# A change to a kernel

A Trainium2 kernel in raw Bass. Each change is traced through the code before it is run; then its result is given, and at the end why.

## The inputs

From the reference program:

~~~python
D_MODEL = 1024
BATCH = 1
SEQ = 256
DEPTH = 4
N_MIXERS = 3
N_FOX_LAYERS = (DEPTH + 2) // 3
N_HGRN_LAYERS = (DEPTH + 1) // 3
N_CONV_LAYERS = DEPTH // 3
FOX_HEADS = 16
FOX_HEAD_DIM = D_MODEL // FOX_HEADS
FOX_BLOCK = 128
FOX_IN_WIDTH = 3 * D_MODEL + FOX_HEADS
FORGET_BIAS_INIT = 1.0
HGRN_EXPAND = 128
HGRN_HEADS = D_MODEL // HGRN_EXPAND
HGRN_KEY_DIM = HGRN_EXPAND
HGRN_VAL_DIM = D_MODEL // HGRN_HEADS
HGRN_KEY_WIDTH = HGRN_HEADS * HGRN_KEY_DIM
HGRN_VAL_WIDTH = HGRN_HEADS * HGRN_VAL_DIM
HGRN_IN_WIDTH = 2 * HGRN_KEY_WIDTH + 2 * HGRN_VAL_WIDTH
HGRN_CHUNK = 64
CONV_WIDTH = 3
N_GROUPS = 4
EXPERTS_PER_GROUP = 8
N_EXPERTS = N_GROUPS * EXPERTS_PER_GROUP
TOP_K = 2
EXPERT_DIM = 256
DEEPNORM_ALPHA = (2 * DEPTH) ** 0.25
DEEPNORM_BETA = (8 * DEPTH) ** -0.25
LN_EPS = 1e-5
RMS_EPS = 1e-6
kernel_name = 'hybrid_fox_hgrn2_shortconv_hmoe_deepnorm'
_drawn_inputs = setup_inputs
def setup_inputs(seed: int = 0) -> dict:
    key = jax.random.key(seed)
    ks = jax.random.split(key, 22)
    d = D_MODEL
    return {
        'x': _normal(ks[0], (BATCH, SEQ, d), 1.0),
        'ln_mix_g': 1.0 + _normal(ks[1], (DEPTH, d), 0.02),
        'ln_mix_b': _normal(ks[2], (DEPTH, d), 0.02),
        'ln_ffn_g': 1.0 + _normal(ks[3], (DEPTH, d), 0.02),
        'ln_ffn_b': _normal(ks[4], (DEPTH, d), 0.02),
        'fox_w_in': _normal(ks[5], (N_FOX_LAYERS, d, FOX_IN_WIDTH), d ** -0.5),
        'fox_b_f': FORGET_BIAS_INIT + _normal(ks[6], (N_FOX_LAYERS, FOX_HEADS), 0.1),
        'fox_w_out': _normal(ks[7], (N_FOX_LAYERS, d, d), d ** -0.5 * DEEPNORM_BETA),
        'hgrn_w_in': _normal(ks[8], (N_HGRN_LAYERS, d, HGRN_IN_WIDTH), d ** -0.5),
        'hgrn_lb_logits': _normal(ks[9], (DEPTH, HGRN_KEY_WIDTH), 0.1),
        'hgrn_norm_g': 1.0 + _normal(ks[10], (N_HGRN_LAYERS, HGRN_VAL_DIM), 0.02),
        'hgrn_w_out': _normal(ks[11], (N_HGRN_LAYERS, HGRN_VAL_WIDTH, d), HGRN_VAL_WIDTH ** -0.5 * DEEPNORM_BETA),
        'conv_w_in': _normal(ks[12], (N_CONV_LAYERS, d, 3 * d), d ** -0.5),
        'conv_w': _normal(ks[13], (N_CONV_LAYERS, CONV_WIDTH, d), CONV_WIDTH ** -0.5),
        'conv_w_out': _normal(ks[14], (N_CONV_LAYERS, d, d), d ** -0.5 * DEEPNORM_BETA),
        'moe_w_group': _normal(ks[15], (DEPTH, d, N_GROUPS), d ** -0.5),
        'moe_b_group': _normal(ks[16], (DEPTH, N_GROUPS), 0.01),
        'moe_w_expert': _normal(ks[17], (DEPTH, d, N_EXPERTS), d ** -0.5),
        'moe_b_expert': _normal(ks[18], (DEPTH, N_EXPERTS), 0.01),
        'moe_w_gate': _normal(ks[19], (DEPTH, N_EXPERTS, d, EXPERT_DIM), d ** -0.5),
        'moe_w_up': _normal(ks[20], (DEPTH, N_EXPERTS, d, EXPERT_DIM), d ** -0.5),
        'moe_w_down': _normal(ks[21], (DEPTH, N_EXPERTS, EXPERT_DIM, d), EXPERT_DIM ** -0.5 * DEEPNORM_BETA),
    }
def setup_inputs(seed=0):
    import zlib
    import numpy as np
    out = dict(_drawn_inputs(seed))
    spreads = {}
    factors = {'fox_b_f': 3.877,
     'hgrn_lb_logits': 6.402,
     'hgrn_norm_g': 7.12,
     'moe_b_group': 8.0,
     'moe_b_expert': 8.0}
    for name, (base, spread) in spreads.items():
        noise = np.random.default_rng([zlib.crc32(name.encode()), seed]).standard_normal(out[name].shape)
        drawn = base * np.exp(spread * noise) if base else spread * noise
        out[name] = __import__('jax').numpy.asarray(drawn.astype(out[name].dtype))
    for name, factor in factors.items():
        out[name] = (out[name] * factor).astype(out[name].dtype)
    return out
~~~

## The kernel

This version passes the check below. Parts that the changes do not touch are left out, as marked.

~~~python
import math
from contextlib import ExitStack
import numpy as np
import concourse.bass as bass
from concourse import mybir
F32 = mybir.dt.float32
I32 = mybir.dt.int32
ACT = mybir.ActivationFunctionType
ALU = mybir.AluOpType
AX = mybir.AxisListType.X
P = 128
D = 1024
KD = D // P
T = 256
TC = T // P
DEPTH = 4
HEADS, HD = 16, 64
HH, HK = 8, 128
CW = 3
NG, EG = 4, 8
NE = NG * EG
ED = 256
FC = ED // P
HB = 512
NH = D // HB
# ... lines 26 to 35 left out
UNIT = 4096
RING = 6
EARLY = 5
SLOTS = RING + EARLY + 1
# ... lines 40 to 43 left out
KINDS = [layer % 3 for layer in range(DEPTH)]
IN_UNITS = {0: 6, 1: 8, 2: 6}
# ... lines 46 to 51 left out
def slot_plan():
    at, nth, held = {}, {}, [0] * SLOTS
    order = list(range(RING))
    e0, e1, e2, e3, e4, last = range(RING, SLOTS)
    def put(unit, slot):
        held[slot] += 1
        at[unit], nth[unit] = slot, held[slot]
    for l in range(DEPTH):
# ... lines 60 to 68 stand in the diff
    return at, nth
SLOT_OF, NTH = slot_plan()
# ... lines 71 to 75 left out
def constants():
    i, j = np.arange(P)[:, None], np.arange(P)[None, :]
    parts = {
# ... lines 79 to 102 left out
SHARED = KD * T + MIXER_TABLES + KD * (NG + NE)
MOE_SCRATCH = UNIT - SHARED
EARLY_AT = 4960
O_AT = 10240
TABLES_AT = EARLY_AT + EARLY * UNIT - TABLES.shape[1]
AHEAD = 3
LAG, HELD = 4, 5
# ... lines 110 to 116 stand in the diff
        self.of = {"A": 0, "V": 0}
        self.user, self.before = {}, {}
    def add(self, key, bank, drainers):
        self.no[key] = len(self.no) + 1
        self.bank[key], self.drains[key] = bank, []
        for d in drainers:
            self.of[d] += 1
            self.drains[key].append((d, self.of[d]))
        self.before[key] = self.user.get(bank)
        self.user[bank] = key
    def mark(self, name, banks):
        self.before[name] = [self.user[b] for b in banks if b in self.user]
def X_ORDER(j):
    return [(c, half) for half in range(2) for c in range(TC)] if j >= 0 and j % 2 else [(c, half) for c in range(TC) for half in range(2)]
def X_DRAINS(j, c, half):
    return "AV"[c] if j < 0 else ("AA", "VV")[c if j % 2 else half]
def plan():
    f = Fills()
    turn = [0]
    def rot(n, base=0):
        turn[0] += 1
        return base + turn[0] % n
# ... lines 139 to 144 stand in the diff
            if p == 3:
                between()
            f.add((name, l, p), banks[at], drainer)
    transposed_x(-1)
    for l in range(DEPTH):
        kind = KINDS[l]
        if kind == 0:
# ... lines 152 to 158 left out
            for h in range(AHEAD, HEADS + LAG + 2):
                banks = 8 if h < HEADS - 2 else 4
# ... lines 161 to 166 left out
        elif kind == 1:
# ... lines 168 to 189 left out
            for c in range(TC):
                f.add(("sc", l, h, c), c, "V")
            f.add(("dg", l, h), 2, "V")
# ... lines 193 to 211 stand in the diff
    return f
FILLS = plan()
def build(nc, a, out):
    with ExitStack() as ctx:
        def sb(name, shape, dt=F32):
            return ctx.enter_context(nc.sbuf_tensor(name, shape, dt))
        def sem(name):
            return ctx.enter_context(nc.semaphore(name))
# ... lines 220 to 223 left out
        memory = sb("memory", [P, SHARED + EARLY_AT + EARLY * UNIT])
        work = memory[:, SHARED:]
        extra = work[:, O_AT + TC * D:]
# ... lines 227 to 229 left out
        psum = ctx.enter_context(nc.psum_tensor("psum", [P, 8, HB], F32))
# ... lines 231 to 236 left out
        alpha_i, causal, iota, rev = (table(n) for n in ("alpha", "causal", "iota", "rev"))
        def region(t, at, shape):
            n = int(np.prod(shape))
            v = t[:, at:at + n]
            if len(shape) == 1:
                return v
            names = "abcd"[:len(shape)]
            spec = f"p ({' '.join(names)}) -> p {' '.join(names)}"
            return v.rearrange(spec, **{k: s for k, s in zip(names[:-1], shape[:-1])})
        xT = region(memory, 0, [KD, T])
# ... lines 247 to 258 left out
        sm = region(extra, 608, [HELD, 384])
        pT = region(extra, 608 + HELD * 384, [4, 384])
        psums = region(extra, 608 + (HELD + 4) * 384, [HEADS, TC])
# ... lines 262 to 267 stand in the diff
        g23 = region(extra, 10240, [HH, T // 8])
        hgrn_parts = region(extra, 0, [2, KD // 2, HB])
        oT = region(work, 0, [KD, T])
# ... lines 271 to 290 left out
        PADT = T + CW - 1
        zT = region(work, 2048, [KD, PADT])
        yT = region(work, 2048 + KD * PADT, [KD, T])
# ... lines 294 to 299 left out
        rank = region(scratch, 2816, [TC, NE])
# ... lines 301 to 304 left out
        stats = region(small, 0, [TC, 2, 6])
# ... lines 306 to 337 left out
        unit_used, half_ready = sem("unit_used"), sem("half_ready")
        columns_used, columns_ready = sem("columns_used"), sem("columns_ready")
        pair_gathered, pair_ready = sem("pair_gathered"), sem("pair_ready")
        bank_filled = sem("bank_filled")
        drained_by = {"A": sem("drained_act"), "V": sem("drained_dve")}
        x_ready, z_ready = [sem(f"x_ready{c}") for c in range(TC)], sem("z_ready")
        nmr_ready, last_ready = sem("nmr_ready"), sem("last_ready")
        var_ready, seed_ready = sem("var_ready"), sem("seed_ready")
        ones_set = sem("ones_set")
        residual_made = sem("residual_made")
        dve_step, act_step = sem("dve_step"), sem("act_step")
# ... lines 349 to 354 stand in the diff
            sem(n) for n in ("sg_ready", "qd_ready", "kd_ready", "ssq_ready", "on_ready"))
        ssqe_ready, rms_seed = sem("ssqe_ready"), sem("rms_seed")
        on_soon, pool_step = sem("on_soon"), sem("pool_step")
        odd_ready, level_picked = sem("odd_ready"), sem("level_picked")
        products_made, two_ready = sem("products_made"), sem("two_ready")
        pad_set, y_conv = sem("pad_set"), sem("y_conv")
# ... lines 361 to 371 left out
        def filled(key):
            return bank_filled, FILLS.no[key]
        def drained(key, part=-1):
            engine, count = FILLS.drains[key][part]
            return drained_by[engine], count
        def nmr_count(j, c):
            return 3 * (j // 2) + (c + 1 if j % 2 == 0 else TC + 1)
        def bank(key, n=HB, at=0):
            return psum[:, FILLS.bank[key], at:at + n]
        def landed(*unit):
            return unit_in[SLOT_OF[unit]], 16 * NTH[unit]
        def slot(*unit):
            n = SLOT_OF[unit]
            if n == SLOTS - 1:
                return memory[:, 0:UNIT]
            return ring[:, n, :] if n < RING else region(work, EARLY_AT + (n - RING) * UNIT, [UNIT])
        def moe_used(l, v):
            return unit_used, NQ * QU * l + v + 1
# ... lines 390 to 396 stand in the diff
            return filled((name, l, 2 * (m % 2) + 1))
# ... lines 398 to 405 left out
        def _(sp):
# ... lines 407 to 433 left out
            def first_load(l, v):
                s = SLOT_OF["moe", l, v]
                if s == SLOTS - 1:
                    sp.wait_ge(residual_made, l + 1)
                    sp.dma_start(slot("moe", l, v)[:, 0:KD * T], a["units"][MOE_AT[l] + v][:, 0:KD * T]).then_inc(soon_in, 16)
                    sp.wait_ge(*filled(("rank", l)))
# ... lines 440 to 445 stand in the diff
                    sp.wait_ge(*filled(("v", l, 7)))
# ... lines 447 to 453 stand in the diff
                for v in range(NQ * QU):
                    if v < SLOTS:
                        first_load(l, v)
                    else:
                        sp.wait_ge(*moe_used(l, v - SLOTS))
# ... lines 459 to 483 left out
        def _(pool):
# ... lines 485 to 498 left out
            def step(ins):
                steps[0] += 1
                ins.then_inc(pool_step, 1)
                pool.wait_ge(pool_step, steps[0])
# ... lines 503 to 517 left out
            for l in range(DEPTH):
# ... lines 519 to 533 left out
                if kind == 0:
# ... lines 535 to 541 left out
                    for h in range(HEADS):
                        pool.wait_ge(rsum_ready, j * HEADS + h + 1)
                        for c, cols in enumerate((slice(0, P), slice(P, 3 * P))):
                            e = sm[:, h % HELD, cols]
                            ins = nc.gpsimd.tensor_tensor(e, e, rsum[:, h % 4, c:c + 1].to_broadcast([P, cols.stop - cols.start]), ALU.mult)
# ... lines 547 to 578 left out
        def _(pe):
# ... lines 580 to 582 left out
            def free(key):
                before = FILLS.before[key]
                for b in before if isinstance(before, list) else [before] if before else []:
                    for part in range(len(FILLS.drains[b])):
                        pe.wait_ge(*drained(b, part))
# ... lines 588 to 595 left out
            def x_transposes(j, c, half):
                if j < 0:
                    pe.wait_ge(x_in[c], 16)
                else:
                    pe.wait_ge(x_ready[c], 2 * j + (2 if c and j % 2 == 0 else half + 1))
                transposes(("xT", j, c, half), [x[:, c, (4 * half + i) * P:(4 * half + i + 1) * P] for i in range(4)])
# ... lines 602 to 621 left out
            def seven_products(l, n, name, sums, parts, between=None):
                left, right = (slot("mix", l, n + h).rearrange("p (k c) -> p k c", k=KD) for h in range(NH))
                low, high = slice(0, KD // 2), slice(KD // 2, KD)
                s1, s2, s3, s4 = (sums[:, i] for i in range(4))
                operands = {1: (xT[:, low, 0:P], left[:, low]), 2: (xT[:, high, 0:P], left[:, high]),
# ... lines 627 to 633 stand in the diff
                    if between and p == 3:
                        between()
# ... lines 636 to 641 left out
                    tokens, weights = operands[p]
# ... lines 643 to 647 left out
                    last.then_inc(bank_filled, 1)
            def residual(chunks=range(TC)):
                for c in chunks:
                    for k in range(KD):
# ... lines 652 to 677 stand in the diff
                for m in range(2):
                    weights_unit(l, m, "q", 2 * m)
# ... lines 680 to 710 left out
                for h in range(AHEAD, HEADS + LAG + 2):
# ... lines 712 to 721 left out
                    if h >= LAG + 3 and h % 2:
# ... lines 723 to 729 left out
                        for keys in range(TC):
                            for s in range(2):
                                g = 2 * pair + s
                                to = psum[s * HD:(s + 1) * HD, FILLS.bank[key], keys * P:T]
                                last = nc.tensor.matmul(to, v_sb[:, keys, g * HD:(g + 1) * HD], pT[:, g % 4, keys * T:keys * P + T],
# ... lines 735 to 745 stand in the diff
                pe.wait_ge(tables_in, 16 * (l + 1))
                for h in range(NH):
# ... lines 748 to 762 left out
                for h in range(HH + 2):
# ... lines 764 to 803 left out
                    if h >= 2:
# ... lines 805 to 814 left out
                        nc.tensor.matmul(bank(key, P, P), scT[:, g % 2, 1, :], ih[1],
                                         start=False, stop=True).then_inc(bank_filled, 1)
                    if h == HH:
# ... lines 818 to 844 stand in the diff
                        last = nc.tensor.matmul(psum[:, to, (at + i) * P:(at + i + 1) * P], x[:, c, k * P:(k + 1) * P], sel[:, par, c, :],
                                                start=(c == 0), stop=(c == TC - 1))
# ... lines 847 to 977 left out
                        last = nc.tensor.matmul(bank(("logits", l), NG + NE, c * 64), xT[:, k, c * P:(c + 1) * P],
                                                w_router[:, k, :], start=(k == 0), stop=(k == KD - 1))
# ... lines 980 to 1003 left out
        def _(act):
            steps = [0]
            def step(ins):
                steps[0] += 1
                ins.then_inc(act_step, 1)
                act.wait_ge(act_step, steps[0])
            def drain(key, dst, src, func=ACT.Copy, **kw):
                act.wait_ge(*filled(key))
                nc.scalar.activation(dst, src, func, **kw).then_inc(drained_by["A"], 1)
            def scaled(j, k, dst, src):
                return nc.scalar.activation(dst, src, ACT.Identity, scale=affine_t[:, j, 0, k:k + 1], bias=affine_t[:, j, 1, k:k + 1])
            def x_drains(j, chunks):
                for c in chunks:
                    for half in range(2):
                        key = ("xT", j, c, half)
                        if j < 0:
                            drain(key, xT[:, 4 * half:4 * half + 4, 0:P], bank(key).rearrange("p (k t) -> p k t", k=4))
                            continue
                        if X_DRAINS(j, c, half) == "AA":
                            act.wait_ge(*filled(key))
                            for i in range(4):
                                ins = scaled(j, 4 * half + i, xT[:, 4 * half + i, c * P:(c + 1) * P], bank(key, P, i * P))
                                if i % 2:
                                    ins.then_inc(drained_by["A"], 1)
# ... lines 1028 to 1040 left out
            def inverse_roots(of, mid, to, ready, n, done, **kw):
                act.wait_ge(ready, n)
                step(nc.scalar.activation(mid, of, ACT.Ln, **kw))
                nc.scalar.activation(to, mid, ACT.Exp, scale=-0.5).then_inc(done, 1)
            def root(j, c):
                inverse_roots(mv[:, c, 1:2], lnv[:, c:c + 1], rstd[:, c:c + 1], var_ready, TC * j + c + 1, seed_ready, bias=ln_eps)
# ... lines 1047 to 1061 stand in the diff
                if j < 2 * DEPTH - 1:
                    normalised(j, 0, range(NH))
                    x_drains(j, [0])
# ... lines 1065 to 1206 left out
            for l in range(DEPTH):
                if KINDS[l] == 0:
                    attention(l, KINDS[:l].count(0))
                elif KINDS[l] == 1:
# ... lines 1211 to 1217 stand in the diff
                runs = more_path(act, l, runs, experts_more)
# ... lines 1219 to 1221 left out
        def _(dve):
            v = nc.vector
            steps = [0]
            def step(ins):
                steps[0] += 1
                ins.then_inc(dve_step, 1)
                dve.wait_ge(dve_step, steps[0])
            def over(t, n):
                return t.unsqueeze(len(t.shape)).to_broadcast([*t.shape, n])
            def x_drains(j, chunks):
                for c in chunks:
                    for half in range(2):
                        key = ("xT", j, c, half)
                        if j < 0:
                            dve.wait_ge(*filled(key))
                            v.tensor_copy(xT[:, 4 * half:4 * half + 4, P:T],
                                          bank(key).rearrange("p (k t) -> p k t", k=4)).then_inc(drained_by["V"], 1)
                            continue
                        if X_DRAINS(j, c, half) == "VV":
                            dve.wait_ge(*filled(key))
                            for k in range(4 * half, 4 * half + 4):
                                ins = v.tensor_scalar(xT[:, k, c * P:(c + 1) * P], bank(key, P, k % 4 * P), affine_t[:, j, 0, k:k + 1],
                                                      affine_t[:, j, 1, k:k + 1], ALU.mult, ALU.add)
                                if k % 2:
                                    ins.then_inc(drained_by["V"], 1)
            def o_drains(l):
                key = ("oT", l, 1, 1)
                dve.wait_ge(*filled(key))
                v.tensor_copy(oT[:, 4:8, P:T], bank(key).rearrange("p (k t) -> p k t", k=4)).then_inc(drained_by["V"], 1)
            def refine(y, val, tmp):
                step(v.tensor_tensor(tmp, y, y, ALU.mult))
# ... lines 1253 to 1265 stand in the diff
                    step(v.scalar_tensor_tensor(out=tmp, in0=var, scalar=LN_EPS, in1=y, op0=ALU.add, op1=ALU.mult))
                    step(v.scalar_tensor_tensor(out=tmp, in0=tmp, scalar=-0.5, in1=y, op0=ALU.mult, op1=ALU.mult))
                    step(v.scalar_tensor_tensor(out=y, in0=tmp, scalar=1.5, in1=y, op0=ALU.add, op1=ALU.mult))
                def shift(c):
                    v.scalar_tensor_tensor(out=nmr[:, c:c + 1], in0=mv[:, c, 0:1], scalar=-1.0, in1=rstd[:, c:c + 1],
                                           op0=ALU.mult, op1=ALU.mult).then_inc(nmr_ready, 1)
                def normalised(c, halves=range(NH)):
# ... lines 1273 to 1281 stand in the diff
                        statistics(c)
                        for h in range(NH):
                            ins = v.scalar_tensor_tensor(out=x[:, c, h * HB:(h + 1) * HB], in0=z[c][h], scalar=mv[:, c, 0:1],
# ... lines 1285 to 1291 left out
                elif j % 2:
# ... lines 1293 to 1296 left out
                    root(1)
                    normalised(1)
# ... lines 1299 to 1326 stand in the diff
            def blocks(l, n):
                left, right = (slot("mix", l, n + h).rearrange("p (k c) -> p k c", k=KD) for h in range(NH))
# ... lines 1329 to 1350 stand in the diff
                    key = (name, l, p)
                    h, c, copied = {2: (0, 0, 1), 4: (0, 1, 7), 3: (1, 0, 6)}[p]
                    dve.wait_ge(*drained((name, l, copied)))
# ... lines 1354 to 1357 left out
                    v.tensor_tensor(at(h, c), at(h, c), bank(key), ALU.add).then_inc(drained_by["V"], 1)
            def attention(l, j):
# ... lines 1360 to 1371 left out
                for m in range(4):
                    key = ("k", l, m)
                    dve.wait_ge(*filled(key))
                    for s in range(2):
# ... lines 1376 to 1381 stand in the diff
                v.tensor_copy(cum[0:HEADS, 0, :], c16)
                v.tensor_scalar(cum[0:HEADS, 1, :], c16, -1.0, None, ALU.mult).then_inc(drained_by["V"], 1)
# ... lines 1384 to 1397 left out
                        v.tensor_copy(pT[:, g % 4, :], bank(key, 3 * P)).then_inc(drained_by["V"], 1)
# ... lines 1399 to 1402 left out
                        v.tensor_copy(oT[:, pair, :], bank(key, T)).then_inc(drained_by["V"], 1)
# ... lines 1404 to 1427 left out
            def hgrn(l):
# ... lines 1429 to 1467 left out
                for h in range(HH + 2):
# ... lines 1469 to 1493 left out
                    if 1 <= h <= HH:
                        g = h - 1
                        to = scT[:, g % 2, 0:TC, :]
# ... lines 1497 to 1501 left out
                        for i in range(1, NM):
# ... lines 1503 to 1506 left out
                            else:
                                ins.then_inc(drained_by["V"], TC)
# ... lines 1509 to 1514 stand in the diff
                        dve.wait_ge(*filled(key))
# ... lines 1516 to 1525 left out
                refine(y, val, tmp)
# ... lines 1527 to 1534 stand in the diff
                    key = ("h", l, m)
                    two = slice(2 * m, 2 * m + 2)
                    dve.wait_ge(*drained(("c", l, m)))
                    dve.wait_ge(*filled(key))
# ... lines 1539 to 1542 left out
                    for w in range(CW):
                        for k in (2 * m, 2 * m + 1):
# ... lines 1545 to 1547 left out
                            else:
                                ins = v.scalar_tensor_tensor(out=yT[:, k, :], in0=z, scalar=tap, in1=yT[:, k, :],
# ... lines 1550 to 1555 stand in the diff
                        if part == 0:
                            ins = v.tensor_reduce(largest, of, AX, ALU.max)
                        elif part == 1:
                            ins = v.tensor_tensor(ranks, of, over(largest, n), ALU.is_equal)
                        elif part == 2:
                            back = rev[:, 0:n].unsqueeze(1).unsqueeze(1).to_broadcast([P, TC, of.shape[2], n])
                            ins = v.tensor_tensor(ranks, ranks, back, ALU.mult)
                        elif part == 3:
                            ins = v.tensor_reduce(at, ranks, AX, ALU.max)
                        else:
                            ins = v.tensor_tensor(onehot, ranks, over(at, n), ALU.is_equal)
# ... lines 1567 to 1593 left out
                v.tensor_reduce(cmax, bank(key, NE, 2 * NE), AX, ALU.max).then_inc(drained_by["V"], 1)
# ... lines 1595 to 1627 left out
            def experts(l):
# ... lines 1629 to 1633 left out
                             lambda: select(first, i * 2 + (n0 + par + 1), i * (2 * QE) + (par + 1) * QE, 1 - par))
                for par in range(2):
# ... lines 1636 to 1642 stand in the diff
                        n = runs * MORE + w * NQ + q
                        dve.wait_ge(more["shifted"], runs * (NW - 1) + w + 1)
# ... lines 1645 to 1653 left out
            for l in range(DEPTH):
                if KINDS[l] == 0:
                    attention(l, KINDS[:l].count(0))
                elif KINDS[l] == 1:
# ... lines 1658 to 1664 stand in the diff
                dve.wait_ge(more["combined"], runs * MORE + FREE)
                norm(2 * l + 1)
INS = ["x", "ln_ffn_g", "ln_ffn_b", "fox_b_f", "hgrn_lb_logits", "hgrn_norm_g", "conv_w",
       "moe_w_group", "moe_b_group", "moe_w_expert", "moe_b_expert"]
def packed(inputs):
# ... lines 1670 to 1672 left out
    for l in range(DEPTH):
        kind, j = KINDS[l], KINDS[:l].count(KINDS[l])
# ... lines 1675 to 1709 left out
~~~

## The check

Each version is built for the chip and then run in the instruction-level simulator with its race detector on. The run must end, and the outputs must be finite and agree with the reference within bounds. A version can fail by a data race, a semaphore race, a deadlock, NaN or inf, wrong values, a read of memory that it has not written, or a refusal by the build. The simulator fills memory that was never written with NaN and refuses most reads of bytes that still belong to an earlier tile.

## Change 1, to the kernel above

~~~diff
--- before.py
+++ after.py
@@ -60,9 +60,9 @@
         for m in range(MIX_UNITS[KINDS[l]]):
             put(("mix", l, m), order[m % RING])
         r = [order[k] for k in range(RING)]
-        cycle = {0: r[2:] + [e3, e4, e0, e2, e1] + r[:2],
-                 1: r[4:] + r[:2] + [e0, e1, e2, e3, e4] + r[2:4],
-                 2: [e1, e2, e3, e4] + r[2:] + [r[0], e0, r[1]]}[KINDS[l]] + [last]
+        cycle = {0: r[2:] + [e3, e0, e2, e1, e4, r[1], r[0]],
+                 1: r[4:] + r[:2] + [e0, e3, e4, e1, e2, r[3], r[2]],
+                 2: [e2, e3, e4] + r[2:] + [e1, r[1], e0, r[0]]}[KINDS[l]] + [last]
         for v in range(NQ * QU):
             put(("moe", l, v), cycle[v % SLOTS])
         order = [s for s in (cycle * 2)[NQ * QU % SLOTS:][:SLOTS] if s < RING]
@@ -110,7 +110,9 @@
 SOON = 6
 PRODUCTS = ((1, "x", "A"), (2, "w", "V"), (6, "x", "A"), (5, "z", "A"), (4, "v", "V"), (7, "x", "A"), (3, "z", "V"))
 JOINED = [(0, 0), (1, 1), (0, 1), (1, 0)]
+OUT_BANKS = {1: 0, 2: 4, 6: 0, 5: 5, "r": 7, 3: 5, 7: 0, 4: 6}
 SEVEN = [("v", 0), ("fg", 1), ("g", 1), ("i", 1), ("v", 3)]
+SUMS = [("in", 0), ("out", 0), ("in", 1), ("out", 1), ("out", 2), ("in", 3), ("out", 3)]
 class Fills:
     def __init__(self):
         self.no, self.bank, self.drains = {}, {}, {}
@@ -139,6 +141,16 @@
     def transposed_x(j):
         for c, half in X_ORDER(j):
             f.add(("xT", j, c, half), rot(4), X_DRAINS(j, c, half))
+    def out(l, between=lambda: None):
+        for p in (1, 2, 6, 5, "r", 3, 7):
+            f.add(("out", l, p), OUT_BANKS[p], "V" if p in (2, "r", 3) else "A")
+            if p == 1:
+                between()
+        for half in range(2):
+            f.add(("xT", 2 * l, 0, half), 1 + half, X_DRAINS(2 * l, 0, half))
+        f.add(("out", l, 4), OUT_BANKS[4], "V")
+        for half in range(2):
+            f.add(("xT", 2 * l, 1, half), (3, 0)[half], X_DRAINS(2 * l, 1, half))
     def seven(name, l, between=lambda: None):
         banks = {at: rot(8) for at in "xwzv"}
         for p, at, drainer in PRODUCTS:
@@ -193,19 +205,14 @@
             f.add(("pv", l, h - 1), 7, "V")
             for c in range(TC):
                 f.add(("oT", l, c, 0), 6 - 3 * c, "A")
-            f.mark(("z banks", l, 0), range(4, 6))
             f.add(("pv", l, h), 1, "V")
-            f.mark(("z banks", l, 1), range(6, 8))
-            for c in range(TC):
-                f.add(("oT", l, c, 1), 2 + c, "AV"[c])
         else:
             for name, drainer in (("b", "A"), ("c", "A"), ("h", "V")):
                 for m in range(4):
                     f.add((name, l, m), rot(8), drainer)
-        f.mark(("z banks", l), range(4, 8))
-        transposed_x(2 * l)
-        f.add(("logits", l), rot(4), "V")
-        f.add(("rank", l), rot(4), "V")
+        out(l, lambda: [f.add(("oT", l, c, 1), 2 + c, "AV"[c]) for c in range(TC)] if kind == 1 else None)
+        f.add(("logits", l), 1, "V")
+        f.add(("rank", l), 2, "V")
         f.mark(("moe banks", l), range(4))
         if l < DEPTH - 1:
             transposed_x(2 * l + 1)
@@ -262,6 +269,10 @@
         nmax = region(extra, 640 + (HELD + 4) * 384, [HELD, TC])
         rsum = region(extra, 656 + (HELD + 4) * 384, [4, TC])
         fox_parts = region(work, EARLY_AT + (EARLY - 2) * UNIT, [2, KD // 2, HB])
+        out_sums = {k: region(work, 0 if k == 2 else 2048, [4, KD // 2, P]) for k in range(3)}
+        out_parts = {0: region(work, EARLY_AT + (EARLY - 1) * UNIT, [2, KD // 2, HB]),
+                     1: region(extra, 0, [2, KD // 2, HB]),
+                     2: region(work, EARLY_AT + UNIT, [2, KD // 2, HB])}
         hgrn_sums = region(extra, 7168, [4, KD // 2, P])
         g45 = region(extra, 9216, [HH, T // 8, 2])
         g3 = region(extra, 9728, [HH, T // 8, 2])
@@ -349,6 +360,7 @@
         lfz_ready, lfe_ready, lf_ready = sem("lfz_ready"), sem("lfe_ready"), sem("lf_ready")
         p_ready, rsum_ready, p_normal = sem("p_ready"), sem("rsum_ready"), sem("p_normal")
         sums_ready, parts_ready, gate_ready = sem("sums_ready"), sem("parts_ready"), sem("gate_ready")
+        out_parts_ready = sem("out_parts_ready")
         fg_ready, log_ready = sem("fg_ready"), sem("log_ready")
         lbx_ready, lbe_ready, diag_ready = sem("lbx_ready"), sem("lbe_ready"), sem("diag_ready")
         sg_ready, qd_ready, kd_ready, ssq_ready, on_ready = (
@@ -390,7 +402,7 @@
         def mix_used(l, m):
             kind = KINDS[l]
             if m >= IN_UNITS[kind]:
-                return (half_ready, 2 * l + 1) if m == IN_UNITS[kind] else (z_ready, TC * (2 * l + 1))
+                return filled(("out", l, 4 if m == IN_UNITS[kind] else 7))
             name = {0: "qqkkvv", 1: "ffqqggii", 2: "bbcchh"}[kind][m]
             if name in "vig" or (kind == 1 and name == "f"):
                 return filled((("fg" if name == "f" else name), l, 3 if m % 2 else 4))
@@ -440,6 +452,8 @@
                     sp.dma_start(slot("moe", l, v)[:, KD * T:], a["units"][MOE_AT[l] + v][:, KD * T:]).then_inc(unit_in[s], 16)
                 elif s < RING:
                     sp.wait_ge(*mix_used(l, [m for m in range(MIX_UNITS[KINDS[l]]) if SLOT_OF["mix", l, m] == s][-1]))
+                elif s == RING + {0: 4, 1: 1, 2: 1}[KINDS[l]] or KINDS[l] == 1 and s == RING + 2:
+                    sp.wait_ge(*filled(("out", l, 5)))
                 elif KINDS[l] == 1:
                     sp.wait_ge(*filled(("oT", l, TC - 1, 1)))
                 elif KINDS[l] == 0 and s == RING + EARLY - 2:
@@ -447,7 +461,7 @@
                 elif KINDS[l] == 0 and s <= RING + 2:
                     sp.wait_ge(*filled(("O", l, HEADS // 2 - 1)))
                 elif KINDS[l] == 2 and s == RING:
-                    sp.wait_ge(z_ready, TC * (2 * l + 1))
+                    sp.wait_ge(*filled(("out", l, 4)))
                 elif l:
                     sp.wait_ge(*moe_used(l - 1, NQ * QU - 1))
             def experts(l):
@@ -627,7 +641,7 @@
                             6: (s2, parts[:, 1]), 5: (s1, parts[:, 0]), 4: (xT[:, high, P:T], left[:, high]),
                             7: (s3, right[:, low]), 3: (s4, right[:, high])}
                 needs = {6: (2, 2), 5: (2, 2), 4: (2, 4), 7: (3, 4), 3: (4, 4)}
-                part_count, sum_count = 4 * SEVEN.index((name, l)), 4 * [j for j in range(DEPTH) if KINDS[j] < 2].index(l)
+                part_count, sum_count = 4 * SEVEN.index((name, l)), 4 * SUMS.index(("in", l))
                 pe.wait_ge(*landed("mix", l, n))
                 for p, at, _ in PRODUCTS:
                     key = (name, l, p)
@@ -652,26 +666,51 @@
                         last = nc.tensor.matmul(psum[:, 4 + NH * c + k // 4, k % 4 * P:(k % 4 + 1) * P], xT[:, k, c * P:(c + 1) * P], alpha_i,
                                                 start=(k % 4 == 0), stop=False, skip_group_check=True)
                 return last
-            def output_projection(l, lhs, between=None, pairs=False):
-                for h in range(NH):
-                    n = IN_UNITS[KINDS[l]] + h
-                    pe.wait_ge(*landed("mix", l, n))
-                    w = slot("mix", l, n).rearrange("p (k c) -> p k c", k=KD)
-                    for part in [range(KD // 2), range(KD // 2, KD)] if between and h == 0 else [range(KD)]:
-                        if between and h == 0 and part[0]:
-                            between()
-                        for c in range(TC):
-                            for k in part:
-                                if (h, c) == (NH - 1, TC - 1) and k >= KD - 3 and k < KD - 1:
-                                    x_transposes(2 * l, 0, k - (KD - 3))
-                                if pairs and (h, c) == (0, 0):
-                                    pe.wait_ge(*drained(("O", l, k)))
-                                last = nc.tensor.matmul(psum[:, 4 + NH * c + h, :], lhs[:, k, c * P:(c + 1) * P], w[:, k, :],
-                                                        start=False, stop=(k == KD - 1), skip_group_check=True)
-                            if h == NH - 1:
-                                last.then_inc(z_ready, 1)
-                    if h == 0:
-                        last.then_inc(half_ready, 1)
+            def out_residual(l, p, c, h, start=True):
+                for i in range(KD // 2):
+                    k = KD // 2 * h + i
+                    last = nc.tensor.matmul(bank(("out", l, p), P, i * P), xT[:, k, c * P:(c + 1) * P], alpha_i,
+                                            start=start and i == 0, stop=(p == "r" and i == KD // 2 - 1), skip_group_check=True)
+                return last
+            def output_projection(l, lhs, lhs_wait, between=None):
+                n = IN_UNITS[KINDS[l]]
+                left, right = (slot("mix", l, n + h).rearrange("p (k c) -> p k c", k=KD) for h in range(NH))
+                low, high = slice(0, KD // 2), slice(KD // 2, KD)
+                sums, parts = out_sums[KINDS[l]], out_parts[KINDS[l]]
+                part_count, sum_count = 4 * l, 4 * SUMS.index(("out", l))
+                def product(p, tokens, weights, begins, halfway=None):
+                    for k in range(KD // 2):
+                        if halfway and k >= KD // 2 - 2:
+                            halfway(k - (KD // 2 - 2))
+                        if p in (1, 2):
+                            lhs_wait(KD // 2 * (p - 1) + k)
+                        last = nc.tensor.matmul(bank(("out", l, p)), tokens[:, k, :], weights[:, k, :],
+                                                start=(begins and k == 0), stop=(k == KD // 2 - 1), skip_group_check=True)
+                    last.then_inc(bank_filled, 1)
+                pe.wait_ge(*landed("mix", l, n))
+                free(("out", l, 1))
+                product(1, lhs[:, low, 0:P], left[:, low], True)
+                if between:
+                    between()
+                product(2, lhs[:, high, 0:P], left[:, high], False)
+                pe.wait_ge(sums_ready, sum_count + 2)
+                pe.wait_ge(out_parts_ready, part_count + 2)
+                free(("out", l, 6))
+                product(6, sums[:, 1], parts[:, 1], False)
+                free(("out", l, 5))
+                product(5, sums[:, 0], parts[:, 0], True)
+                free(("out", l, "r"))
+                out_residual(l, "r", 1, 1).then_inc(bank_filled, 1)
+                free(("out", l, 3))
+                out_residual(l, 3, 0, 1, False)
+                pe.wait_ge(*landed("mix", l, n + 1))
+                pe.wait_ge(sums_ready, sum_count + 4)
+                product(3, sums[:, 3], right[:, high], False)
+                free(("out", l, 7))
+                pe.wait_ge(out_parts_ready, part_count + 3)
+                product(7, sums[:, 2], right[:, low], False)
+                pe.wait_ge(out_parts_ready, part_count + 4)
+                product(4, lhs[:, high, P:T], left[:, high], False, lambda half: x_transposes(2 * l, 0, half))
             def o_transposes(l, c, half):
                 transposes(("oT", l, c, half), [o_sb[:, c, (4 * half + i) * P:(4 * half + i + 1) * P] for i in range(4)])
             def attention(l, j):
@@ -735,11 +774,12 @@
                                                         start=(keys == 0), stop=(keys == TC - 1), skip_group_check=True)
                         last.then_inc(bank_filled, 1)
                     if h == HEADS + 1:
-                        free(("z banks", l))
-                        residual([0])
+                        free(("out", l, 2))
+                        out_residual(l, 2, 0, 0)
                     if h == HEADS + 3:
-                        residual([1])
-                output_projection(l, oT, pairs=True)
+                        free(("out", l, 4))
+                        out_residual(l, 4, 1, 0)
+                output_projection(l, oT, lambda k: pe.wait_ge(*drained(("O", l, k))))
             def hgrn(l):
                 seven_products(l, 0, "fg", hgrn_sums, hgrn_parts)
                 pe.wait_ge(diag_ready, 1)
@@ -818,27 +858,25 @@
                         for c in range(TC):
                             pe.wait_ge(on_soon, c + 1)
                             o_transposes(l, c, 0)
-                        free(("z banks", l, 0))
-                        residual([0])
-                free(("z banks", l, 1))
-                residual([1])
+                        free(("out", l, 2))
+                        out_residual(l, 2, 0, 0)
                 def last_heads():
+                    free(("out", l, 4))
+                    out_residual(l, 4, 1, 0)
                     for c in range(TC):
                         pe.wait_ge(on_ready, c + 1)
                         o_transposes(l, c, 1)
-                    pe.wait_ge(*drained(("oT", l, 0, 1)))
-                    pe.wait_ge(*drained(("oT", l, 1, 1)))
-                pe.wait_ge(*drained(("oT", l, 1, 0)))
-                output_projection(l, oT, last_heads)
+                output_projection(l, oT, lambda k: pe.wait_ge(*drained(("oT", l, 0, k // 4))) if k % 4 == 0 else None, last_heads)
             def convolution(l):
                 for i, name in enumerate("bch"):
                     for m in range(2):
                         weights_unit(l, 2 * i + m, name, 2 * m)
-                free(("z banks", l))
+                free(("out", l, 2))
                 pe.wait_ge(tables_in, 16 * (l + 1))
-                residual()
-                pe.wait_ge(y_conv, 4)
-                output_projection(l, yT)
+                out_residual(l, 2, 0, 0)
+                free(("out", l, 4))
+                out_residual(l, 4, 1, 0)
+                output_projection(l, yT, lambda k: pe.wait_ge(y_conv, k // 2 + 1) if k % 2 == 0 else None)
             def gather_blocks(par, blocks, to, at=0):
                 for i, k in enumerate(blocks):
                     for c in range(TC):
@@ -1047,15 +1085,22 @@
             def normalised(j, c, halves):
                 act.wait_ge(nmr_ready, nmr_count(j, c))
                 for h in halves:
-                    nc.scalar.activation(x[:, c, h * HB:(h + 1) * HB], psum[:, 4 + NH * c + h, :], ACT.Identity,
+                    to = x[:, c, h * HB:(h + 1) * HB]
+                    nc.scalar.activation(to, psum[:, 4 + NH * c + h, :] if j % 2 else to, ACT.Identity,
                                          scale=rstd[:, c:c + 1], bias=nmr[:, c:c + 1]).then_inc(x_ready[c], 1)
-            def norm_in_turn(j):
-                root(j, 0)
-                normalised(j, 0, range(NH))
-                x_drains(j, [0])
-                root(j, 1)
-                normalised(j, 1, [0])
-                x_drains(j, [1])
+            def out_drain(l, p):
+                h, c = {1: (0, 0), 6: (1, 0), 5: (1, 1), 7: (0, 1)}[p]
+                drain(("out", l, p), x[:, c, h * HB:(h + 1) * HB], bank(("out", l, p)))
+            def norm_in_turn(l):
+                for p in (1, 6, 5):
+                    out_drain(l, p)
+                root(2 * l, 0)
+                out_drain(l, 7)
+                normalised(2 * l, 0, range(NH))
+                x_drains(2 * l, [0])
+                root(2 * l, 1)
+                normalised(2 * l, 1, [0])
+                x_drains(2 * l, [1])
             def norm(j):
                 for c in range(TC):
                     root(j, c)
@@ -1211,7 +1256,7 @@
                     hgrn(l)
                 else:
                     convolution(l)
-                norm_in_turn(2 * l)
+                norm_in_turn(l)
                 act.wait_ge(dge_ready, l + 1)
                 nc.scalar.activation(ege, dge, ACT.Exp).then_inc(ege_ready, 1)
                 experts(l)
@@ -1253,13 +1298,15 @@
                 step(v.tensor_tensor(tmp, tmp, val, ALU.mult))
                 step(v.tensor_scalar(tmp, tmp, -0.5, 1.5, ALU.mult, ALU.add))
                 step(v.tensor_tensor(y, y, tmp, ALU.mult))
-            def norm(j):
-                z = [[psum[:, 4 + NH * c + h, :] for h in range(NH)] for c in range(TC)]
-                def statistics(c):
-                    dve.wait_ge(z_ready, TC * j + c + 1)
-                    step(v.bn_stats(stats[:, c, 1, :], z[c][1]))
+            def norm(j, lhs=None):
+                z = [[psum[:, 4 + NH * c + h, :] if j % 2 else x[:, c, h * HB:(h + 1) * HB] for h in range(NH)] for c in range(TC)]
+                def aggregate(c):
                     v.bn_aggr(mv[:, c, :], stats[:, c, :, :]).then_inc(var_ready, 1)
                     dve.wait_ge(var_ready, TC * j + c + 1)
+                def statistics(c):
+                    dve.wait_ge(z_ready, TC * (j // 2) + c + 1)
+                    step(v.bn_stats(stats[:, c, 1, :], z[c][1]))
+                    aggregate(c)
                 def root(c):
                     dve.wait_ge(seed_ready, TC * j + c + 1)
                     y, var, tmp = rstd[:, c:c + 1], mv[:, c, 1:2], nt[:, c:c + 1]
@@ -1273,9 +1320,10 @@
                     for h in halves:
                         v.tensor_scalar(x[:, c, h * HB:(h + 1) * HB], z[c][h], mv[:, c, 0:1], rstd[:, c:c + 1],
                                         ALU.subtract, ALU.mult).then_inc(x_ready[c], 1)
-                dve.wait_ge(half_ready, j + 1)
-                for c in range(TC):
-                    v.bn_stats(stats[:, c, 0, :], z[c][0])
+                if j % 2:
+                    dve.wait_ge(half_ready, j // 2 + 1)
+                    for c in range(TC):
+                        v.bn_stats(stats[:, c, 0, :], z[c][0])
                 if j == 2 * DEPTH - 1:
                     dve.wait_ge(last_in, 32)
                     for c in range(TC):
@@ -1299,28 +1347,51 @@
                     if j < 2 * DEPTH - 1:
                         x_drains(j, [1])
                 else:
-                    statistics(0)
+                    l, sums = j // 2, out_sums[KINDS[j // 2]]
+                    in_width = IN_UNITS[KINDS[l]]
+                    def added(c, h, p, copied):
+                        dve.wait_ge(*drained(("out", l, copied)))
+                        dve.wait_ge(*filled(("out", l, p)))
+                        v.tensor_tensor(z[c][h], z[c][h], bank(("out", l, p)), ALU.add).then_inc(drained_by["V"], 1)
+                        dve.wait_ge(*drained(("out", l, p)))
+                    later_sums(*token_sums(l, "out", lhs, sums))
+                    if KINDS[l] < 2:
+                        weight_sums(l, in_width, "out", out_parts[KINDS[l]], (3,))
+                    added(0, 0, 2, 1)
+                    v.bn_stats(stats[:, 0, 0, :], z[0][0])
+                    weight_sums(l, in_width, "out", out_parts[KINDS[l]], (4,))
+                    added(1, 1, "r", 5)
+                    added(0, 1, 3, 6)
+                    step(v.bn_stats(stats[:, 0, 1, :], z[0][1]))
+                    aggregate(0)
                     root(0)
                     shift(0)
+                    dve.wait_ge(*drained(("out", l, 7)))
+                    step(v.tensor_tensor(z[1][1], z[1][1], z[1][0], ALU.add))
+                    v.bn_stats(stats[:, 1, 1, :], z[1][1])
                     x_drains(j, [0])
-                    statistics(1)
+                    added(1, 0, 4, 7)
+                    step(v.bn_stats(stats[:, 1, 0, :], z[1][0]))
+                    aggregate(1)
                     root(1)
                     shift(1)
                     normalised(1, [1])
                     x_drains(j, [1])
             low, high = slice(0, KD // 2), slice(KD // 2, KD)
-            def input_sums(l, sums):
-                for c in range(TC):
-                    for half in range(2):
-                        dve.wait_ge(*drained(("xT", 2 * l - 1, c, half)))
-                count = 4 * [j for j in range(DEPTH) if KINDS[j] < 2].index(l)
-                x11, x12, x21, x22 = (xT[:, half, c * P:(c + 1) * P] for c in range(TC) for half in (low, high))
+            def token_sums(l, of, tokens, sums):
+                count = 4 * SUMS.index((of, l))
+                x11, x12, x21, x22 = (tokens[:, half, c * P:(c + 1) * P] for c in range(TC) for half in (low, high))
                 s1, s2, s3, s4 = (sums[:, i] for i in range(4))
                 v.tensor_tensor(s1, x21, x22, ALU.add).then_inc(sums_ready, 1)
                 dve.wait_ge(sums_ready, count + 1)
                 v.tensor_tensor(s2, s1, x11, ALU.subtract).then_inc(sums_ready, 1)
                 dve.wait_ge(sums_ready, count + 2)
                 return s3, s4, x11, x12, x21, s2
+            def input_sums(l, sums):
+                for c in range(TC):
+                    for half in range(2):
+                        dve.wait_ge(*drained(("xT", 2 * l - 1, c, half)))
+                return token_sums(l, "in", xT, sums)
             def later_sums(s3, s4, x11, x12, x21, s2):
                 v.tensor_tensor(s3, x11, x21, ALU.subtract).then_inc(sums_ready, 1)
                 v.tensor_tensor(s4, x12, s2, ALU.subtract).then_inc(sums_ready, 1)
@@ -1329,22 +1400,22 @@
                 return left[:, low], left[:, high], right[:, low], right[:, high]
             def weight_sums(l, n, name, parts, numbers):
                 b11, b21, b12, b22 = blocks(l, n)
-                count = 4 * SEVEN.index((name, l))
+                ready, count = (out_parts_ready, 4 * l) if name == "out" else (parts_ready, 4 * SEVEN.index((name, l)))
                 for i in numbers:
                     if i == 1:
                         dve.wait_ge(*landed("mix", l, n))
                         dve.wait_ge(*landed("mix", l, n + 1))
                         ins = v.tensor_tensor(parts[:, 0], b12, b11, ALU.subtract)
                     elif i == 2:
-                        dve.wait_ge(parts_ready, count + 1)
+                        dve.wait_ge(ready, count + 1)
                         ins = v.tensor_tensor(parts[:, 1], b22, parts[:, 0], ALU.subtract)
                     elif i == 3:
                         ins = v.tensor_tensor(b12, b22, b12, ALU.subtract)
                     else:
-                        dve.wait_ge(parts_ready, count + 2)
+                        dve.wait_ge(ready, count + 2)
                         dve.wait_ge(*filled((name, l, 2)))
                         ins = v.tensor_tensor(b21, b21, parts[:, 1], ALU.subtract)
-                    ins.then_inc(parts_ready, 1)
+                    ins.then_inc(ready, 1)
             def joined(name, l, to, products):
                 at = lambda h, c: to[:, c, h * HB:(h + 1) * HB]
                 for p in products:
@@ -1376,6 +1447,7 @@
                         ins = v.tensor_copy(ka[0:HD, 4 * m + s:4 * m + s + 3:2, :],
                                             psum[HD * s:HD * (s + 1), FILLS.bank[key], :].rearrange("p (m t) -> p m t", m=2))
                     ins.then_inc(drained_by["V"], 1)
+                weight_sums(l, IN_UNITS[0], "out", out_parts[0], (1, 2))
                 key = ("cum", l)
                 dve.wait_ge(*filled(key))
                 c16 = psum[0:HEADS, FILLS.bank[key], 0:T]
@@ -1509,6 +1581,8 @@
                         dve.wait_ge(*drained(("sc", l, g, TC - 1)))
                         dve.wait_ge(*filled(("dg", l, g)))
                         v.copy_predicated(to, both(ident.bitcast(I32)), bank(("dg", l, g), T).rearrange("p (c t) -> p c t", c=TC)).then_inc(drained_by["V"], 1)
+                    if h == HH + 1:
+                        weight_sums(l, IN_UNITS[1], "out", out_parts[1], (1,))
                     if h >= 2:
                         g = h - 2
                         key = ("pv", l, g)
@@ -1527,8 +1601,13 @@
                 for c in range(TC):
                     o = o_sb[:, c, SOON * HK:].rearrange("p (h v) -> p h v", v=HK)
                     v.tensor_tensor(o, o, over(rms[:, c, late], HK), ALU.mult).then_inc(on_ready, 1)
+                weight_sums(l, IN_UNITS[1], "out", out_parts[1], (2,))
                 o_drains(l)
+                for c in range(TC):
+                    for half in range(2):
+                        dve.wait_ge(*drained(("oT", l, c, half)))
             def convolution(l):
+                weight_sums(l, IN_UNITS[2], "out", out_parts[2], (1, 2, 3))
                 dve.wait_ge(taps_in, 16 * CW)
                 dve.wait_ge(pad_set, 1)
                 for m in range(4):
@@ -1550,6 +1629,7 @@
                                                              op0=ALU.mult, op1=ALU.add)
                         step(ins)
                     v.tensor_tensor(yT[:, two, :], yT[:, two, :], bT[:, two, :], ALU.mult).then_inc(y_conv, 1)
+                dve.wait_ge(y_conv, 4)
             def first_best(*searches):
                 for part in range(5):
                     for of, n, largest, at, ranks, onehot in searches:
@@ -1636,7 +1716,7 @@
                     q = NQ - 2 + par
                     quad(first, n0 + q, (lambda: select(first, n0 + q + 1, (q + 1) * QE, 1 - par)) if par == 0 else None)
             def experts_more(l, runs):
-                dve.wait_ge(z_ready, TC * (2 * l + 2))
+                dve.wait_ge(z_ready, TC * (l + 1))
                 with dve.Fori(0, NW - 1) as w:
                     v.tensor_scalar(rank, rank, float(-W), None, ALU.add).then_inc(more["shifted"], 1)
                     with dve.Fori(0, NQ) as q:
@@ -1658,7 +1738,9 @@
                     hgrn(l)
                 else:
                     convolution(l)
-                norm(2 * l)
+                if KINDS[l] == 0:
+                    dve.wait_ge(*drained(("O", l, HEADS // 2 - 1)))
+                norm(2 * l, yT if KINDS[l] == 2 else oT)
                 router(l)
                 experts(l)
                 runs = more_path(dve, l, runs, experts_more)
~~~

### Trace

1. The diff, in its order.
- `cycle`: new slot order for the first expert units of each kind.
- `OUT_BANKS`, `SUMS`: banks 0, 4, 5, 6, 7 for the output products; numbering for `sums_ready`.
- `out` in `plan`: eight output fills and four `xT` fills; logits in bank 1, rank in bank 2. The "z banks" marks go.
- `out_sums`, `out_parts`: SBUF operands inside `work`. `out_parts_ready`: new semaphore.
- `mix_used`, `first_load`: new reuse waits on `filled(("out", l, ...))`.
- PE: `out_residual` and a seven-product `output_projection`; attention, hgrn and convolution call it.
- ACT: `out_drain` copies products 1, 6, 5, 7 into `x`; the even norms read `x`.
- DVE: `added`, `token_sums`, `weight_sums(..., "out", ...)`, new norm order. `z_ready` and `half_ready` now count odd norms only.

2. Algebra. S1=x21+x22, S2=S1-x11, S3=x11-x21, S4=x12-S2; T1=b12-b11, T2=b22-T1, T3=b22-b12, and b21 becomes b21-T2.
- Bank 0 takes P1, then P1+P6, then P1+P6+P7. The drains put P1 in x[0,0], U2=P1+P6 in x[0,1] and U3=U2+P7 in x[1,0].
- Bank 5 takes P5, copied to x[1,1], and then residual and P3 with no start, so x[0,1] gets U2+P5+P3+residual.
- x[1,1] gets P5 + r + U3, and x[1,0] gets U3 + residual + P4 with the negated T4. x[0,0] gets P1 + P2 + residual.
All four blocks are the Winograd results.

3. PSUM bits. `out_residual(l, 2, 0, 0)` starts bank 4 at i=0; i=1..3 find clear bits and overwrite, which matches the Trainium skill's PSUM page on `first_mm`. Product 2 then adds. Bank 6 works alike. For bank 5, `free(("out", l, 3))` waits for the ACT copy of product 5 before the residual is added with `start=False`. For bank 0, `free` before 6 and 7 waits for the ACT drains of 1 and 6. No bank is read while PE writes it.

4. Fill numbering. Plan: 1, (hgrn `oT` half 1, twice), 2, 6, 5, r, 3, 7, xT(0,0), xT(0,1), 4, xT(1,0), xT(1,1). PE: product 1, `between()`, 2, 6, 5, r, 3, 7, then product 4 with `halfway` at k=2 and k=3, its increment after k=3. The orders agree.

5. Does the transpose inside product 4 deadlock? It needs `x_ready[0]`, which needs `root(0)` and `shift(0)` on DVE and `normalised(2l, 0)` on ACT. DVE reaches these after `added(0, 0, 2, 1)`, T4, `added(1, 1, "r", 5)` and `added(0, 1, 3, 6)`. ACT reaches them after drains 1, 6, 5, 7. None of these waits for product 4, and DVE waits for it only after `x_drains(j, [0])`. No cycle.

6. Sum counts. `SUMS` gives in0=0, out0=4, in1=8, out1=12, out2=16, in3=20, out3=24. DVE produces four each in that order, and PE's output projection uses base+2 and base+4. `out_parts_ready` has base 4l, four per layer. `z_ready` for odd j is 2*(j//2)+c+1; experts_more waits for TC*(l+1). These agree.

7. `x` as accumulator. Is old `x` still needed? The residual reads `xT`, not `x`. PE transposes of `x` precede product 1 on PE, whose MATMULs complete in order, so `filled(("out", l, 1))` covers them. `added` waits for its own drain count after each add, and the U3 add is a `step`. Closed.

8. Are the residual reads of `xT` safe? r and 3 are issued before the new transposes, and the `xT` drains wait for those fills. Closed.

9. Who still reads the out parts when an expert load replaces them? Kind 0: `out_parts[0]` starts at EARLY_AT+4*4096 = 21344 and holds 2*4*512 = 4096 columns, exactly slot RING+4. Its load waits on `sp.wait_ge(*filled(("out", l, 5)))`. The readers of the parts are:
- PE product 6, reading parts[1], before product 5;
- PE product 5, reading parts[0];
- DVE number 2, reading parts[0], covered by PE's wait for part_count + 2;
- DVE number 4: `v.tensor_tensor(b21, b21, parts[:, 1], ALU.subtract)`, reading parts[1].

10. Does filled 5 imply that number 4 is done? Before product 5, PE waits for `sums_ready` +2, `out_parts_ready` +2, `free(6)` (the ACT drain of 1) and `free(5)` (the previous user of bank 5, before the projection). The value +4 is awaited only before product 4, after 5, r, 3 and 7. DVE issues number 4 after s3, s4, number 3, `added(0, 0, 2, 1)` and `bn_stats`. So the increment of `bank_filled` for product 5 carries nothing about number 4.

11. Does SP gain the order elsewhere? At l=0 the cycle is r[2:], e3, e0, e2, e1, e4, r[1], r[0], last. Before e4 SP waits for input units, for `filled(("v", l, 7))` and for `filled(("O", l, 7))`, all earlier PE events. The waits for filled 7 and filled 4 belong to r[1] and r[0], after e4. The branch chain takes one branch, so nothing is added for e4 in the printed lines; the plain load itself stands in lines left out. The input projection differs: there product 4, needing parts 4, precedes 7, and the `fox_parts` slot waits for v 7. The output order puts 7 before 4 and waits only for 5.

12. The same in the other kinds. Kind 1: parts at work 12288..16384, with parts[1] = 14336..16384 inside e2 (13152..17248), whose load also waits for filled 5. Kind 2: parts at EARLY_AT+UNIT, exactly e1, with the same wait. There numbers 1 to 3 come early, but number 4 still follows `added(0, 0, 2, 1)`.

13. Is the gap only nominal? PE still has products 6 and 5, each four 512-column fp32 matmuls, while DVE has two 512-column sums, a 2048-element subtraction, an add, a `bn_stats` and then the 2048-element number 4. The two spans are comparable, and no semaphore ties them. The DMA write of parts[1] and the DVE read of it are unordered.

14. Remaining reuse. Left slot: filled 4, its last reader. Right slot: filled 7, after 3, and number 3 is covered by part_count + 3. e0 in kind 2 overlaps `yT` (4112..6160) and waits for filled 4; the DVE sum reads are covered by `sums_ready` + 4. Those close. Whether hgrn's scratch under `out_parts[1]` is dead at h == HH+1 rests on lines left out.

15. Weighing. Algebra, banks, counts and progress hold. The fault met first is in layer 0: the expert load into slot RING+4 after product 5 against the DVE read of `parts[:, 1]` for T4, with no ordering path; layers 1 to 3 repeat it. Wrong values would need the DMA to land first, while the race detector needs only the missing order. The forecast is a data race in SBUF.

Verdict before the run: it fails with a data race (chance of passing: 21 in 100).

### Result

The version failed with a data race.

~~~text
RaceCondition: Single-core race (core 0)
WRITE(memory) without proper synchronization with prior op READ(memory) which is DVE instruction #139, but this WRITE is only synchronized with DVE instructions through #133. The current op is SDMA packets on HWDGE queue of SP (qSPDynamicHW) engines 0,1,2,3,4,5,6,7,8,9,10,11,12,13,14,15 (#22 on engine 0).
Prior Instruction I-8604 : DVE TensorTensor wait:S[bank_filled]>=63 out=[dt.float32@ring_set+2048:[[24576, 128], [1, 2048]]] in=[dt.float32@ring_set+2048:[[24576, 128], [1, 2048]], dt.float32@memory_set+26624:[[28672, 128], [1, 2048]]] op=AluOpType.subtract  update:S[out_parts_ready]++1
Current Instruction I-85 :  SP DMACopy wait:S[bank_filled]>=65 out=[dt.float32@memory_set+24576:[[28672, 128], [1, 4096]]] in=[dt.float32@in_units_set+8388608:[[4096, 128], [1, 4096]]] queue=qSPDynamicHW mode=Copy oob_is_err=True cce_op=AluOpType.bypass single_packet=False ant_dge_precooked=True  update:S[unit_in10]+=16
~~~

## Trying a fix

Steps 9 to 12 found it: SP's load behind `bank_filled`>=65, product 5, overwrites `parts[:, 1]` while DVE #139, number 4, may still read it; SP is ordered only through #133. SP also needs `out_parts_ready` at 4l+4; this one branch serves all three kinds.

~~~diff
--- before.py
+++ after.py
@@ -455,4 +455,5 @@
                 elif s == RING + {0: 4, 1: 1, 2: 1}[KINDS[l]] or KINDS[l] == 1 and s == RING + 2:
                     sp.wait_ge(*filled(("out", l, 5)))
+                    sp.wait_ge(out_parts_ready, 4 * l + 4)
                 elif KINDS[l] == 1:
                     sp.wait_ge(*filled(("oT", l, TC - 1, 1)))
~~~

Product 5 still covers the PE reads of both parts, and 4l+4 covers the DVE read for number 4. That step needs the two output units, the sums, product 2 and earlier copies, but likely no expert load, so no cycle. Later increments follow number 4 on DVE. The main risk is a second fault in regions behind left-out lines, such as hgrn scratch under `out_parts[1]`; a pass is the likelier outcome. Chance of passing: 68 in 100.

The patched version passed the check.

The pass confirms the missing order between the DVE read and SP's load, and shows no second fault; the patched version was not run on a chip. The patch cures the fault: the loads in that branch can no longer start between product 5 and number 4. For slot RING+1 in kind 1 it adds more order than needed, since that slot holds only part of `parts[:, 0]`, which number 4 does not read.

## Why change 1 failed

The rule is in the Trainium skill's architecture page: unsynced concurrent access to the same memory is a real hazard. Before the change the output projection made no sums of weights, so DVE had no such read behind these loads. A chip is exposed too: a DMA landing first would make DVE subtract expert weights, not T2, from b21. Whether it would land first is not run.

The trace in hindsight. The forecast was right, and by the true cause. Step 10 decided it: product 5's increment "carries nothing about number 4"; step 9 had named the reader and the slot.

Steps 9 and 10 hold. Step 13's "The two spans are comparable" is a guess at timing, and the result does not settle it. Step 11 noted that the plain load stands in left-out lines; the message shows its wait on `bank_filled`. Step 14 left hgrn's scratch open on left-out lines; the patched version's run shows no fault there. The same gap in layers 1 to 3, steps 10 to 12, follows from the printed lines but was not run alone; the patched branch covers them too.

To carry over. When a DMA overwrites a buffer, list every earlier read and write of it and check that the issuing engine's waits, taken together, follow each one; a matmul's completion covers another engine's reads only as far as the waits that PE made beforehand reach them, directly or through a further engine.
